# Main loop rescheduled: q/k normalisation moved ahead of the v convolution, z gate taken inside the first delta pair, stream slots redistributed

A Trainium2 kernel in raw Bass, reviewed for correctness before it was run.

## The reference

~~~python
import math
import jax, jax.numpy as jnp
from jax import lax
import numpy as np
D_MODEL = 2048
BATCH = 1
SEQ = 256
DEPTH = 1
CONV_DIM = D_MODEL
CONV_WIDTH = 3
GDN_K_HEADS = 16
GDN_V_HEADS = 32
GDN_K_DIM = D_MODEL // GDN_K_HEADS
GDN_V_DIM = D_MODEL // GDN_V_HEADS
GDN_QK_WIDTH = GDN_K_HEADS * GDN_K_DIM
GDN_V_WIDTH = GDN_V_HEADS * GDN_V_DIM
GDN_CONV_WIDTH = 4
GDN_CHUNK = 64
FOX_HEADS = 16
FOX_DIM = D_MODEL // FOX_HEADS
FOX_WIDTH = FOX_HEADS * FOX_DIM
Q_BLOCK = 128
D_FF = 4 * D_MODEL
LN_EPS = 1e-5
NORM_EPS = 1e-6
DEEPNORM_ALPHA = (2 * DEPTH) ** 0.25
DEEPNORM_BETA = (8 * DEPTH) ** -0.25
SPLIT_SIZES = (CONV_DIM, CONV_DIM, CONV_DIM,
               GDN_QK_WIDTH, GDN_QK_WIDTH, GDN_V_WIDTH, GDN_V_WIDTH,
               GDN_V_HEADS, GDN_V_HEADS,
               FOX_WIDTH, FOX_WIDTH, FOX_WIDTH, FOX_HEADS,
               D_MODEL, D_MODEL, D_MODEL)
IN_WIDTH = sum(SPLIT_SIZES)
kernel_name = 'hybrid_conv_gdn_fox_gated_merge_deepnorm_adaln'
def layer_norm(x, g, b):
    xf = x.astype(jnp.float32)
    mu = jnp.mean(xf, axis=-1, keepdims=True)
    var = jnp.mean(jnp.square(xf - mu), axis=-1, keepdims=True)
    return ((xf - mu) * lax.rsqrt(var + LN_EPS) * g + b).astype(x.dtype)
def causal_depthwise_conv(x, w):
    width = w.shape[0]
    seq = x.shape[1]
    xp = jnp.pad(x, ((0, 0), (width - 1, 0), (0, 0)))
    out = xp[:, 0:seq] * w[0]
    for i in range(1, width):
        out = out + xp[:, i:i + seq] * w[i]
    return out
def l2_normalize(t):
    tf = t.astype(jnp.float32)
    return tf * lax.rsqrt(jnp.sum(tf * tf, axis=-1, keepdims=True) + NORM_EPS)
def short_conv_branch(b_gate, c_gate, h, conv_w):
    return b_gate * causal_depthwise_conv(c_gate * h, conv_w)
def chunked_gated_delta_rule(q, k, v, beta, g):
    bsz, seq, heads, dk = q.shape
    dv = v.shape[-1]
    n_chunks = seq // GDN_CHUNK
    def chunks(t):
        t = t.reshape((bsz, n_chunks, GDN_CHUNK, heads) + t.shape[3:])
        return jnp.moveaxis(t, 3, 1)
    q = chunks(q) * (dk ** -0.5)
    k = chunks(k)
    v = chunks(v)
    beta = chunks(beta)
    g = jnp.cumsum(chunks(g), axis=-1)
    tril = jnp.tril(jnp.ones((GDN_CHUNK, GDN_CHUNK), dtype=bool))
    strict = jnp.tril(jnp.ones((GDN_CHUNK, GDN_CHUNK), dtype=bool), k=-1)
    decay = jnp.exp(jnp.where(tril, g[..., :, None] - g[..., None, :], -jnp.inf))
    k_beta = k * beta[..., None]
    lower = jnp.where(strict, jnp.einsum('bhncd,bhnsd->bhncs', k_beta, k) * decay, 0.0)
    eye = jnp.eye(GDN_CHUNK, dtype=lower.dtype)
    rhs = jnp.concatenate([v * beta[..., None], k_beta * jnp.exp(g)[..., None]], axis=-1)
    sol = lax.linalg.triangular_solve(lower + eye, rhs, left_side=True, lower=True, unit_diagonal=True)
    u = sol[..., :dv]
    w = sol[..., dv:]
    intra = jnp.where(tril, jnp.einsum('bhncd,bhnsd->bhncs', q, k) * decay, 0.0)
    q_decay = q * jnp.exp(g)[..., None]
    k_state = k * jnp.exp(g[..., -1:] - g)[..., None]
    chunk_decay = jnp.exp(g[..., -1])
    def step(state, xs):
        u_i, w_i, qd_i, intra_i, ks_i, cd_i = xs
        v_new = u_i - jnp.einsum('bhck,bhkv->bhcv', w_i, state)
        o_i = jnp.einsum('bhck,bhkv->bhcv', qd_i, state) + jnp.einsum('bhcs,bhsv->bhcv', intra_i, v_new)
        state = state * cd_i[..., None, None] + jnp.einsum('bhck,bhcv->bhkv', ks_i, v_new)
        return state, o_i
    xs = tuple(jnp.moveaxis(t, 2, 0) for t in (u, w, q_decay, intra, k_state, chunk_decay))
    state0 = jnp.zeros((bsz, heads, dk, dv), jnp.float32)
    _, o = lax.scan(step, state0, xs)
    return jnp.transpose(o, (1, 0, 3, 2, 4)).reshape(bsz, seq, heads, dv)
def gated_deltanet_branch(q, k, v, z, b_logit, a_logit, conv_w, a_log, dt_bias, norm_w):
    bsz, seq, _ = q.shape
    qkv = jax.nn.silu(causal_depthwise_conv(jnp.concatenate([q, k, v], axis=-1), conv_w))
    q, k, v = jnp.split(qkv, [GDN_QK_WIDTH, 2 * GDN_QK_WIDTH], axis=-1)
    rep = GDN_V_HEADS // GDN_K_HEADS
    q = jnp.repeat(l2_normalize(q.reshape(bsz, seq, GDN_K_HEADS, GDN_K_DIM)), rep, axis=2)
    k = jnp.repeat(l2_normalize(k.reshape(bsz, seq, GDN_K_HEADS, GDN_K_DIM)), rep, axis=2)
    v = v.reshape(bsz, seq, GDN_V_HEADS, GDN_V_DIM).astype(jnp.float32)
    beta = jax.nn.sigmoid(b_logit.astype(jnp.float32))
    g = -jnp.exp(a_log.astype(jnp.float32)) * jax.nn.softplus(a_logit.astype(jnp.float32) + dt_bias.astype(jnp.float32))
    o = chunked_gated_delta_rule(q, k, v, beta, g)
    o = o * lax.rsqrt(jnp.mean(o * o, axis=-1, keepdims=True) + NORM_EPS) * norm_w
    o = o * jax.nn.silu(z.reshape(bsz, seq, GDN_V_HEADS, GDN_V_DIM).astype(jnp.float32))
    return o.reshape(bsz, seq, GDN_V_WIDTH).astype(z.dtype)
def forgetting_attention_branch(q, k, v, f_logit, f_bias):
    bsz, seq, _ = q.shape
    def heads(t):
        return t.reshape(bsz, seq, FOX_HEADS, FOX_DIM).transpose(0, 2, 1, 3)
    q, k, v = heads(q), heads(k), heads(v)
    log_f = jax.nn.log_sigmoid(f_logit.astype(jnp.float32) + f_bias.astype(jnp.float32))
    cum = jnp.cumsum(log_f, axis=1).transpose(0, 2, 1)
    scale = FOX_DIM ** -0.5
    outs = []
    for blk in range(seq // Q_BLOCK):
        q0, q1 = blk * Q_BLOCK, (blk + 1) * Q_BLOCK
        s = jnp.einsum('bhqd,bhkd->bhqk', q[:, :, q0:q1], k[:, :, :q1],
                       preferred_element_type=jnp.float32) * scale
        s = s + cum[:, :, q0:q1, None] - cum[:, :, None, :q1]
        causal = (q0 + jnp.arange(Q_BLOCK))[:, None] >= jnp.arange(q1)[None, :]
        p = jax.nn.softmax(jnp.where(causal, s, -jnp.inf), axis=-1)
        outs.append(jnp.einsum('bhqk,bhkd->bhqd', p.astype(v.dtype), v[:, :, :q1]))
    o = jnp.concatenate(outs, axis=2)
    return o.transpose(0, 2, 1, 3).reshape(bsz, seq, FOX_WIDTH)
def setup_inputs(seed: int = 0) -> dict:
    key = jax.random.key(seed)
    ks = jax.random.split(key, 24)
    f32 = jnp.float32
    def nrm(k, shape, scale):
        return jax.random.normal(k, shape, f32) * scale
    x = nrm(ks[0], (BATCH, SEQ, D_MODEL), 1.0)
    c = nrm(ks[1], (BATCH, D_MODEL), 1.0)
    w_ada = nrm(ks[2], (DEPTH, D_MODEL, 6 * D_MODEL), 0.5 * D_MODEL ** -0.5)
    b_ada = nrm(ks[3], (DEPTH, 6 * D_MODEL), 0.02)
    w_in = nrm(ks[4], (DEPTH, D_MODEL, IN_WIDTH), D_MODEL ** -0.5)
    conv_w = nrm(ks[5], (DEPTH, CONV_WIDTH, CONV_DIM), CONV_WIDTH ** -0.5)
    gdn_conv_w = nrm(ks[6], (DEPTH, GDN_CONV_WIDTH, 2 * GDN_QK_WIDTH + GDN_V_WIDTH), GDN_CONV_WIDTH ** -0.5)
    gdn_a_log = jnp.log(jax.random.uniform(ks[7], (DEPTH, GDN_V_HEADS), f32, 1.0, 16.0))
    dt = jnp.exp(jax.random.uniform(ks[8], (DEPTH, GDN_V_HEADS), f32, math.log(1e-3), math.log(1e-1)))
    gdn_dt_bias = dt + jnp.log(-jnp.expm1(-dt))
    gdn_norm_w = 1.0 + nrm(ks[9], (DEPTH, GDN_V_DIM), 0.02)
    fox_f_bias = jax.random.uniform(ks[10], (DEPTH, FOX_HEADS), f32, 1.0, 4.0)
    w_branch_a = nrm(ks[11], (DEPTH, CONV_DIM, D_MODEL), DEEPNORM_BETA * CONV_DIM ** -0.5)
    w_branch_b = nrm(ks[12], (DEPTH, GDN_V_WIDTH, D_MODEL), DEEPNORM_BETA * GDN_V_WIDTH ** -0.5)
    w_branch_c = nrm(ks[13], (DEPTH, FOX_WIDTH, D_MODEL), DEEPNORM_BETA * FOX_WIDTH ** -0.5)
    w_o = nrm(ks[14], (DEPTH, D_MODEL, D_MODEL), DEEPNORM_BETA * D_MODEL ** -0.5)
    ln1_g = 1.0 + nrm(ks[15], (DEPTH, D_MODEL), 0.02)
    ln1_b = nrm(ks[16], (DEPTH, D_MODEL), 0.02)
    w_ff1 = nrm(ks[17], (DEPTH, D_MODEL, D_FF), D_MODEL ** -0.5)
    w_ff2 = nrm(ks[18], (DEPTH, D_FF, D_MODEL), DEEPNORM_BETA * D_FF ** -0.5)
    ln2_g = 1.0 + nrm(ks[19], (DEPTH, D_MODEL), 0.02)
    ln2_b = nrm(ks[20], (DEPTH, D_MODEL), 0.02)
    return {'x': x, 'c': c, 'w_ada': w_ada, 'b_ada': b_ada, 'w_in': w_in, 'conv_w': conv_w,
            'gdn_conv_w': gdn_conv_w, 'gdn_a_log': gdn_a_log, 'gdn_dt_bias': gdn_dt_bias,
            'gdn_norm_w': gdn_norm_w, 'fox_f_bias': fox_f_bias, 'w_branch_a': w_branch_a,
            'w_branch_b': w_branch_b, 'w_branch_c': w_branch_c, 'w_o': w_o, 'ln1_g': ln1_g,
            'ln1_b': ln1_b, 'w_ff1': w_ff1, 'w_ff2': w_ff2, 'ln2_g': ln2_g, 'ln2_b': ln2_b}
def reference(x, c, w_ada, b_ada, w_in, conv_w, gdn_conv_w, gdn_a_log, gdn_dt_bias, gdn_norm_w,
              fox_f_bias, w_branch_a, w_branch_b, w_branch_c, w_o, ln1_g, ln1_b, w_ff1, w_ff2,
              ln2_g, ln2_b):
    split_points = np.cumsum(SPLIT_SIZES)[:-1].tolist()
    c_act = jax.nn.silu(c)
    for l in range(DEPTH):
        mod = c_act @ w_ada[l] + b_ada[l]
        shift1, scale1, gate1, shift2, scale2, gate2 = jnp.split(mod[:, None, :], 6, axis=-1)
        u = x * (1 + scale1) + shift1
        (cb, cc, ch, gq, gk, gv, gz, gb, ga, fq, fk, fv, ff, ma, mb, mc) = jnp.split(
            u @ w_in[l], split_points, axis=-1)
        y_a = short_conv_branch(cb, cc, ch, conv_w[l])
        y_b = gated_deltanet_branch(gq, gk, gv, gz, gb, ga, gdn_conv_w[l], gdn_a_log[l],
                                    gdn_dt_bias[l], gdn_norm_w[l])
        y_c = forgetting_attention_branch(fq, fk, fv, ff, fox_f_bias[l])
        merged = (jax.nn.sigmoid(ma) * (y_a @ w_branch_a[l])
                  + jax.nn.sigmoid(mb) * (y_b @ w_branch_b[l])
                  + jax.nn.sigmoid(mc) * (y_c @ w_branch_c[l]))
        x = layer_norm(DEEPNORM_ALPHA * x + gate1 * (merged @ w_o[l]), ln1_g[l], ln1_b[l])
        u = x * (1 + scale2) + shift2
        h = jnp.square(jax.nn.relu(u @ w_ff1[l]))
        x = layer_norm(DEEPNORM_ALPHA * x + gate2 * (h @ w_ff2[l]), ln2_g[l], ln2_b[l])
    return x
_drawn_inputs = setup_inputs
def setup_inputs(seed=0):
    import zlib
    import numpy as np
    out = dict(_drawn_inputs(seed))
    spreads = {}
    factors = {'b_ada': 3.296,
     'gdn_a_log': 8.0,
     'gdn_dt_bias': 5.622,
     'gdn_norm_w': 64.0,
     'fox_f_bias': 50.088,
     'ln1_g': 2.731,
     'ln1_b': 2.889,
     'ln2_g': 8.485,
     'ln2_b': 8.362,
     'w_branch_c': 2.789}
    for name, (base, spread) in spreads.items():
        noise = np.random.default_rng([zlib.crc32(name.encode()), seed]).standard_normal(out[name].shape)
        drawn = base * np.exp(spread * noise) if base else spread * noise
        out[name] = __import__('jax').numpy.asarray(drawn.astype(out[name].dtype))
    for name, factor in factors.items():
        out[name] = (out[name] * factor).astype(out[name].dtype)
    return out
~~~

## The kernel before

This version passed the check below.

Parts that the change does not touch are left out, as marked.

~~~python
import concourse.bass as bass
from concourse import mybir
from contextlib import ExitStack
import math
F32 = mybir.dt.float32
F32R = mybir.dt.float32r
ALU = mybir.AluOpType
ACT = mybir.ActivationFunctionType
P = 128
S = 256
MT = S // P
D = 2048
KT = D // P
NC = 512
NCH = D // NC
BPC = NC // P
UK = 2
UPJ = KT // UK
RAWS = 4
PARTS = 4
LEAD = 3
DFF = 4 * D
VH = 32
DV = D // VH
CH = 64
NCK = S // CH
FH = 16
KPC = BPC
VPC = NC // DV
PAIRS = KPC // 2
LEVELS = 5
TAPS_A, TAPS_G = 3, 4
LN_EPS, NORM_EPS = 1e-5, 1e-6
LOG_TERMS = 8
ALPHA = 2.0 ** 0.25
BIG = 1e30
NMOD = 6 * NCH
NMOD_FIRST = 2 * NCH
OFF_CB, OFF_CC, OFF_CH = 0, D, 2 * D
OFF_GQ, OFF_GK, OFF_GV, OFF_GZ = 3 * D, 4 * D, 5 * D, 6 * D
OFF_BA = 7 * D
OFF_FQ = 7 * D + 2 * VH
OFF_FK, OFF_FV, OFF_F = OFF_FQ + D, OFF_FQ + 2 * D, OFF_FQ + 3 * D
OFF_MA = OFF_F + FH
NSM = 2 * VH + FH
MAIN_JOBS = (OFF_GQ, OFF_GK, OFF_GV, OFF_GZ, OFF_FQ, OFF_FK, OFF_FV, OFF_CC, OFF_CH, OFF_CB)
J_GQ, J_GK, J_GV, J_GZ, J_FQ, J_FK, J_FV, J_CC, J_CH, J_CB = range(10)
MAIN_UNITS = len(MAIN_JOBS) * UPJ
MODS = (NMOD - NMOD_FIRST) // NCH
MAIN_RAW = MAIN_UNITS + MODS * UPJ
MOD_START = 9
R_MAIN = NMOD_FIRST * UPJ
R_MERGE = R_MAIN + NCH * MAIN_RAW
R_OUT = R_MERGE + 3 * NCH * 2 * UPJ
R_FF = R_OUT + NCH * UPJ
J_MERGE = NCH * len(MAIN_JOBS)
J_OUT = J_MERGE + 3 * NCH * 2
J_FF = J_OUT + NCH
FFQ = DFF // D
FF_JOBS = 2 * NCH
# ... lines 61 to 101 left out
def layer_program(nc, x, c, w_ada, b_ada, w_in, conv_w, gdn_conv_w, gdn_a_log, gdn_dt_bias,
# ... lines 103 to 105 left out
    with ctx:
# ... lines 107 to 152 left out
        QC = sb("QC", [P, BPC, S])
        KC = sb("KC", [P, BPC, S])
        VC = sb("VC", [P, BPC, S])
        FV = VC[:, :, :].rearrange("p (m b) s -> p m (b s)", m=MT)
        SZ = sb("SZ", [P, MT, NC])
        ktok = sb("ktok", [P, MT, NC])
        vtok = sb("vtok", [P, MT, NC])
        FQ = sb("FQ", [P, BPC, S])
        FK = sb("FK", [P, BPC, S])
        X = [dict() for _ in range(2)]
# ... lines 163 to 173 left out
        SC = sb("SC", [P, KPC, 3 * P], at=at0)
        BI = sb("BI", [P, KPC, 3 * P], at=at0 + 4 * KPC * 3 * P)
        PT = sb("PT", [P, KPC, 3 * P], at=at0 + 8 * KPC * 3 * P)
# ... lines 177 to 202 left out
        acc = [ctx.enter_context(nc.psum_tensor(f"acc{p}", [P, MT, NC], F32)) for p in range(2)]
        bank = [ctx.enter_context(nc.psum_tensor(f"bank{p}", [P, NC], F32)) for p in range(4)]
        def signal(name, per=1):
            return Signal(ctx.enter_context(nc.semaphore(name)), per)
# ... lines 207 to 210 left out
        own = {n: ctx.enter_context(nc.semaphore(f"{n}_order")) for n in ("act", "dve", "pool")}
# ... lines 212 to 214 left out
        N = {}
# ... lines 216 to 271 left out
        def _(sp):
            sp.dma_start(rows[0:6 * KT, 0, :], b_ada[0].rearrange("(r p) -> r p", p=P)).then_inc(p_in.sem, 16)
            taps = gdn_conv_w[0].rearrange("w (r p) -> (w r) p", p=P)
            for h in range(2):
                sp.dma_start(rows[0:96, 1 + h, :], taps[96 * h:96 * h + 96, :]).then_inc(p_in.sem, 16)
            sp.dma_start(rows[0:TAPS_A * KT, 3, :], conv_w[0].rearrange("w (r p) -> (w r) p", p=P)).then_inc(p_in.sem, 16)
            sp.dma_start(rows[0:KT, 4, :], c[0].rearrange("(r p) -> r p", p=P)).then_inc(p_in.sem, 16)
            for at, n, src in ((0, VH, gdn_a_log), (VH, VH, gdn_dt_bias), (2 * VH, FH, fox_f_bias)):
                sp.dma_start(gpar[:, at:at + n], src[0].partition_broadcast(P)).then_inc(p_in.sem, 16)
            sp.dma_start(norm_w[:, :], gdn_norm_w[0].partition_broadcast(P)).then_inc(p_in.sem, 16)
            def load(r, rl, src, k0, col):
                if not isinstance(col, int):
                    col = sp.snap(col)
# ... lines 285 to 329 left out
        def _(pool):
# ... lines 331 to 366 left out
            with pool.Fori(0, NCH) as i:
# ... lines 368 to 418 left out
                for m in range(MT):
                    z = SZ[:, m, :].rearrange("p (h d) -> p h d", d=DV)
                    o.do(g.tensor_tensor(z, z, nw, ALU.mult))
                o.after()
                wait("rms_used", 1)
                for m in range(MT):
                    o.do(g.tensor_tensor(vtok[:, m, :], vtok[:, m, :], SZ[:, m, :], ALU.mult), N["yb_tok"], m + 1)
                fence(pool, "pool", i, 6, o)
                o.end(NCH)
# ... lines 428 to 432 left out
        def _(act):
            o = Order(act, own["act"])
            a = nc.scalar
            def activate(dst, src, func, name=None, k=None, **kw):
                o.do(a.activation(dst, src, func, **kw), N[name] if name else None, k)
            def hi_unit(n, u, r, rl):
                act.wait_ge(raw_ready[rl % RAWS].sem, r)
# ... lines 440 to 457 left out
            activate(flat(cwa), bank[0][:, 288:336], ACT.Copy)
            activate(c_act[:, :], bank[0][:, 336:336 + KT], ACT.Silu, "rows_in", 1)
            o.end()
            meet(act, "act", 1, o)
            o.begin(0, 60)
            act.wait_ge(N["mod_first"].sem, NMOD_FIRST + 1)
            for k in range(KT):
                if k % 2 == 0:
                    act.wait_ge(N["x_turned"].sem, k // 2 + 1)
                activate(uT[:, k, :], bank[k // 2 % 4][:, (k % 2) * S:(k % 2 + 1) * S], ACT.Identity,
                         "u_made", k + 1, scale=mod[:, KT + k:KT + k + 1], bias=mod[:, k:k + 1])
            o.after()
            for k in range(4):
# ... lines 471 to 473 left out
            activate(flat(sm), bank[0][:, 0:MT * NSM], ACT.Copy, "small_in", 1)
            activate(gpar[:, 0:VH], gpar[:, 0:VH], ACT.Exp)
            act.wait_ge(N["small_neg"].sem, 1)
            activate(flat(sm), flat(sm), ACT.Exp, "small_exp", 1)
            act.wait_ge(N["small_sp"].sem, 1)
            activate(heads[:, 2, :, :], sm2[:, :, 0:VH], ACT.Exp, scale=-1.0)
            act.wait_ge(N["sums_done"].sem, 1)
            decay_sums = bank[1][:, 0:MT * VH].rearrange("p (m h) -> p m h", m=MT)
            activate(heads[:, 0, :, :], decay_sums, ACT.Copy)
            activate(heads[:, 1, :, :], decay_sums, ACT.Exp)
            activate(flat(cd), bank[2][:, 0:NCK * VH], ACT.Exp)
            activate(flat(fcum), bank[3][:, 0:MT * FH], ACT.Copy, "sums_in", 1)
            act.wait_ge(N["decay_left"].sem, 1)
            activate(heads[:, 4, :, :], heads[:, 4, :, :], ACT.Exp)
            o.end()
            meet(act, "act", 3, o)
            for u in range(LEAD):
                hi_unit(u, u, 16 * ((R_MAIN + u) // RAWS + 1), u)
            with act.Fori(0, NCH) as i:
                o.begin(i, 90)
                count = [0]
                next_slot = slots(i, MAIN_UNITS, 0, MAIN_RAW, R_MAIN, raw_place, count)
                def wait(name, k):
                    act.wait_ge(N[name].sem, N[name].value(i, k))
                def until(job):
                    while count[0] < (job + 1) * KT:
                        next_slot()
                def take_job(job, dst, func=ACT.Copy):
                    until(job)
                    job_wait(act, i * len(MAIN_JOBS) + job)
                    o.do_count(a.activation(dst, acc[job % 2][:, :, :], func),
                               acc_free[job % 2].sem, i * (len(MAIN_JOBS) // 2) + (job // 2 + 2))
                fence(act, "act", i, 1, o)
                for k, job in enumerate((J_GQ, J_GK, J_GV)):
                    if k:
                        wait("turned", k)
                    take_job(job, stage[:, :, :])
                    next_slot()
                    next_slot()
                    next_slot()
                    dst = (QC, KC, VC)[k]
                    wait("conv_made", k + 1)
                    activate(dst[:, :, :], dst[:, :, :], ACT.Silu, "silu_made", k + 1)
                for n in range(4):
                    src = (QC, KC)[n // 2][:, 2 * (n % 2):2 * (n % 2) + 2, :]
                    activate(norm_tmp[n], src.rearrange("p a b -> p (a b)"), ACT.Square, *(("sq_made", 1) if n == 3 else ()))
                next_slot(4)
                wait("ssq_done", 1)
                for n in range(4):
                    activate(norm_tmp[n], bank[n][:, :], ACT.Ln, bias=eps_b[:, 0:1])
                next_slot(2)
                o.after()
                for n in range(4):
                    kw = dict(bias=eps_b[:, 1:2]) if n < 2 else {}
                    activate(norm_tmp[n], norm_tmp[n], ACT.Exp, *(("rn_made", 1) if n == 3 else ()), scale=-0.5, **kw)
                next_slot(4)
                wait("tok_done", 1)
                for m in range(MT):
                    activate(ktok[:, m, :], bank[m][:, :], ACT.Copy, *(("k_tok_in", 1) if m else ()))
                next_slot(2)
                take_job(J_GZ, SZ[:, :, :], ACT.Silu)
                fence(act, "act", i, 2, o)
                next_slot()
                def delta_pair(pair):
                    fence(act, "act", i, 3 + pair, o)
                    next_slot()
                    for e in range(2):
                        k = 2 * pair + e
                        wait("d_made", k + 1)
                        activate(X[e]["V"][:, :, :], X[e]["V"][:, :, :], ACT.Exp, "decay_made", k + 1)
                    next_slot(2)
                    for e in range(2):
                        k = 2 * pair + e
                        wait("low_turned", k + 1)
                        for q in range(4):
                            t, r = divmod(q, 2)
                            activate(X[e]["L"][:, q, :], bank[e][:, q * P:(q + 1) * P], ACT.Copy,
                                     *(("l_made", k + 1) if q == 3 else ()),
                                     scale=cur[:, 2, t, 2 * k + r:2 * k + r + 1])
                    next_slot(5)
                    for e in range(2):
                        k = 2 * pair + e
                        wait("t1_turned", k + 1)
                        activate(flat(X[e]["TT"]), bank[2 + e][:, :], ACT.Copy, "tt1_made", k + 1)
                    next_slot()
                    for l in range(LEVELS):
                        for e in range(2):
                            n = pair * 2 * LEVELS + 2 * l + e + 1
                            wait("v_done", n)
                            activate(flat(X[e]["V"]), bank[e][:, :], ACT.Copy, "v_made", n)
                        next_slot()
                        next_slot()
                    for e in range(2):
                        k = 2 * pair + e
                        wait("wt_done", k + 1)
                        activate(flat(X[e]["WT"]), bank[e][:, :], ACT.Copy, "wt_made", k + 1)
                    next_slot(2)
                    for j in range(NCK):
                        t, h = divmod(j, 2)
                        rows_ = slice(CH * h, CH * h + CH)
                        for e in range(2):
                            k = 2 * pair + e
                            n = pair * 2 * NCK + 2 * j + e + 1
                            wait("qs_done", n)
                            if j:
                                wait("o_made", n - 2)
                            for r in range(2):
                                activate(X[e]["O1"][rows_, r * DV:(r + 1) * DV],
                                         bank[2 + e][rows_, P + r * DV:P + (r + 1) * DV],
                                         ACT.Copy, *(("o1_made", n) if r else ()),
                                         scale=cur[rows_, 1, t, 2 * k + r:2 * k + r + 1])
                        next_slot()
                        next_slot()
                delta_pair(0)
                for n, job in enumerate((J_FQ, J_FK)):
                    if n:
                        wait("f_turned", n)
                    take_job(job, stage[:, :, :])
                    next_slot()
                    next_slot()
                delta_pair(1)
                take_job(J_FV, FV)
                fence(act, "act", i, 5, o)
                next_slot(2)
                wait("rms_in", 1)
                activate(rms[:, :], rms[:, :], ACT.Ln, bias=eps_b[:, 0:1], scale=1.0 / DV)
                o.after()
                activate(rms[:, :], rms[:, :], ACT.Exp, "rms_out", 1, scale=-0.5)
                next_slot(7)
                wait("fmax_made", 1)
                for f in range(KPC):
                    for t in range(MT):
                        s_ = SC[:, f, t * P:(1 + 2 * t) * P]
                        activate(s_, s_, ACT.Exp, bias=fmax[:, 0, MT * f + t:MT * f + t + 1],
                                 accum_out=fmax[:, 1, MT * f + t:MT * f + t + 1])
                o.after()
# ... lines 610 to 616 left out
                next_slot(2)
                take_job(J_CC, stage[:, :, :])
                next_slot()
                wait("prob_turned", 1)
# ... lines 621 to 624 left out
                for n, job in ((1, J_CH), (2, J_CB)):
                    wait("c_turned", n)
                    take_job(job, stage[:, :, :])
                    next_slot(2)
                assert count[0] >= 2 * MAIN_UNITS
                slots_made.append(count[0])
                o.end(NCH)
            meet(act, "act", 4, o)
            def hi_split(dst, src, name, first):
                for n in range(4):
                    activate(dst[:, 4 * n:4 * n + 4, :], src[:, 4 * n:4 * n + 4, :], ACT.Copy, name, first + n)
            for b in range(3):
                o.begin(0, 10)
                if b:
                    job_wait(act, J_MERGE + 2 * NCH * b - 1)
                hi_split(z_hi, yT[b], "y_hi", 4 * b + 1)
                o.do(a.activation(rms[:, 0:1], eps_b[:, 0:1], ACT.Copy))
                o.end()
                with act.Fori(0, NCH) as i:
# ... lines 644 to 654 left out
                    while count[0] < 4 * UPJ:
                        next_slot()
                    o.do(a.activation(rms[:, 0:1], eps_b[:, 0:1], ACT.Copy))
                    o.end(NCH)
            meet(act, "act", 5, o)
# ... lines 660 to 670 left out
            gate_rows(0)
            activate(rms[:, 0:1], eps_b[:, 0:1], ACT.Copy)
            o.end()
            with act.Fori(0, NCH // 2) as i:
# ... lines 675 to 678 left out
            def ln_scale(which):
                for m in range(MT):
                    act.wait_ge(N["ln_var"].sem, which * MT + m + 1)
                    activate(rstd[:, m:m + 1], aggr[:, m, 1:2], ACT.Ln, bias=eps_b[:, 2:3])
                    o.after()
                    activate(rstd[:, m:m + 1], rstd[:, m:m + 1], ACT.Exp, "ln_rstd", which * MT + m + 1, scale=-0.5)
            o.begin(0, 60)
            ln_scale(0)
# ... lines 687 to 729 left out
            ln_scale(1)
            o.do(a.activation(rms[:, 0:1], eps_b[:, 0:1], ACT.Copy))
            o.end()
        @block.vector
        def _(dve):
            o = Order(dve, own["dve"])
            v = nc.vector
            def tt(dst, in0, in1, op, name=None, k=None):
                o.do(v.tensor_tensor(dst, in0, in1, op), N[name] if name else None, k)
            def ts(dst, in0, s1, s2, op0, op1=ALU.bypass, name=None, k=None):
                o.do(v.tensor_scalar(dst, in0, s1, s2, op0, op1), N[name] if name else None, k)
            def stt(dst, in0, scalar, in1, op0, op1, name=None, k=None):
                o.do(v.scalar_tensor_tensor(dst, in0, scalar, in1, op0, op1), N[name] if name else None, k)
            def copy(dst, src, name=None, k=None):
                o.do(v.tensor_copy(dst, src), N[name] if name else None, k)
            def lo_unit(n, u, rl):
                dve.wait_ge(hi_ready.sem, n + 1)
# ... lines 747 to 751 left out
            def mod_unit(m, r, rl, into):
                dve.wait_ge(raw_ready[rl % RAWS].sem, r)
                for q in range(UK):
                    k = UK * m + q
                    src = raw[:, rl % RAWS, q, :]
                    o.after()
                    if k == 0:
                        ts(into, src, c_act[:, 0:1], None, ALU.mult)
                    else:
                        stt(into, src, c_act[:, k:k + 1], into, ALU.mult, ALU.add)
                o.after()
                dve.sem_inc(raw_free.sem, 1)
# ... lines 764 to 786 left out
            with dve.Fori(0, NMOD_FIRST) as i:
# ... lines 788 to 792 left out
                dve.wait_ge(N["mcol_first"].sem, i + 1)
                tt(mod[:, bass.ds(i * BPC, BPC)], bank[0][:, 0:BPC], bada[:, bass.ds(i * BPC, BPC)], ALU.add)
                o.end(NMOD_FIRST)
                dve.sem_inc(N["mod_first"].sem, 1)
            o.begin(0, 40)
            ts(mod[:, KT:2 * KT], mod[:, KT:2 * KT], 1.0, None, ALU.add, name="mod_first", k=NMOD_FIRST + 1)
            for k in range(4):
                dve.wait_ge(N["u_hi_made"].sem, k + 1)
                tt(u_lo[:, 4 * k:4 * k + 4, :], uT[:, 4 * k:4 * k + 4, :], u_hi[:, 4 * k:4 * k + 4, :], ALU.subtract, "u_lo_made", k + 1)
            meet(dve, "dve", 2, o)
            dve.wait_ge(N["small_in"].sem, 1)
            def both(t):
                return t.unsqueeze(1).broadcast_to([P, MT, t.shape[1]])
            ts(sm2[:, :, 0:VH], sm[:, :, 0:VH], -1.0, None, ALU.mult)
            tt(sm2[:, :, VH:2 * VH], sm[:, :, VH:2 * VH], both(gpar[:, VH:2 * VH]), ALU.add)
            stt(sm2[:, :, 2 * VH:NSM], sm[:, :, 2 * VH:NSM], -1.0, both(gpar[:, 2 * VH:2 * VH + FH]), ALU.mult, ALU.subtract)
            o.after()
            ts(flat(sm), flat(sm2), -1.0, None, ALU.mult)
            o.after()
            tt(flat(sm), flat(sm), flat(sm2), ALU.min, "small_neg", 1)
            dve.wait_ge(N["small_exp"].sem, 1)
            ts(flat(log_s), flat(sm), 2.0, None, ALU.add)
            o.after()
            o.do(v.reciprocal(flat(log_s), flat(log_s)))
            o.after()
            tt(flat(log_s), flat(log_s), flat(sm), ALU.mult)
            o.after()
            tt(flat(log_s2), flat(log_s), flat(log_s), ALU.mult)
            o.after()
            ts(flat(sm), flat(log_s2), 1.0 / (2 * LOG_TERMS + 1), None, ALU.mult)
# ... lines 823 to 826 left out
            stt(flat(sm), flat(sm), 1.0, flat(log_s), ALU.add, ALU.mult)
            o.after()
            ts(flat(sm), flat(sm), 2.0, None, ALU.mult)
            o.after()
            stt(flat(sm2), flat(sm2), 0.0, flat(sm), ALU.max, ALU.add, "small_sp", 1)
            o.after()
            stt(sm2[:, :, VH:2 * VH], sm2[:, :, VH:2 * VH], -1.0, both(gpar[:, 0:VH]), ALU.mult, ALU.mult)
            ts(sm2[:, :, 2 * VH:NSM], sm2[:, :, 2 * VH:NSM], -1.0, None, ALU.mult)
            o.after()
            dve.sem_inc(N["logs_made"].sem, 1)
            dve.wait_ge(N["sums_in"].sem, 1)
            tt(heads[:, 3, :, :], heads[:, 2, :, :], heads[:, 1, :, :], ALU.mult)
            tt(heads[:, 4, :, :], bank[1][:, MT * VH:2 * MT * VH].rearrange("p (m h) -> p m h", m=MT), heads[:, 0, :, :],
               ALU.subtract, "decay_left", 1)
            o.end()
            meet(dve, "dve", 3, o)
            for u in range(LEAD):
                lo_unit(u, u, u)
            with dve.Fori(0, NCH) as i:
                o.begin(i, 400)
                count = [0]
                next_slot = slots(i, MAIN_UNITS, 0, MAIN_RAW, R_MAIN, raw_place, count)
                def wait(name, k):
                    dve.wait_ge(N[name].sem, N[name].value(i, k))
                def until(job):
                    while count[0] < (job + 1) * KT:
                        next_slot()
                def taps(dst, srcs, w, ntap, sig_name, sig_k):
                    for n in range(ntap):
                        o.after()
                        for b in range(BPC):
                            tap = ntap - 1 - n
                            last = n == ntap - 1 and b == BPC - 1
                            args = (sig_name, sig_k) if last else (None, None)
                            if n == 0:
                                ts(dst[:, b, :], srcs(b), w(b, tap), None, ALU.mult, name=args[0], k=args[1])
                            else:
                                stt(dst[:, b, n:S], srcs(b)[:, 0:S - n], w(b, tap), dst[:, b, n:S], ALU.mult, ALU.add, *args)
                def mod_columns(n):
                    wait("mcol_done", n + 1)
                    at = i * (MODS * BPC) + (NMOD_FIRST + n) * BPC
                    tt(mod[:, bass.ds(at, BPC)], bank[0][:, 0:BPC], bada[:, bass.ds(at, BPC)], ALU.add, "mod_made", n + 1)
                def halves(n):
                    return lambda b: bank[n + b // 2][:, (b % 2) * S:(b % 2 + 1) * S]
                fence(dve, "dve", i, 1, o)
                copy(cur[:, :, :, :].rearrange("p a m h -> p (a m) h"),
                     heads[:, :, :, :].rearrange("p a m h -> p (a m) h")[:, :, bass.ds(i * VPC, VPC)])
                copy(cur_cd[:, :, :], cd[:, :, bass.ds(i * VPC, VPC)])
                copy(cur_f[:, :, :], fcum[:, :, bass.ds(i * KPC, KPC)])
                for s in range(3):
                    copy(cur_cwg[:, s, :, :], cwg[:, :, bass.ds(i * BPC + s * KT, BPC)])
                copy(cur_cwa[:, :, :], cwa[:, :, bass.ds(i * BPC, BPC)])
                for k, job in enumerate((J_GQ, J_GK, J_GV)):
                    until(job)
                    next_slot()
                    next_slot()
                    wait("turned", k + 1)
                    taps((QC, KC, VC)[k], halves(2 * (k % 2)), lambda b, tap: cur_cwg[:, k, tap, b:b + 1], TAPS_G, "conv_made", k + 1)
                    next_slot()
                next_slot(7)
                wait("rn_made", 1)
                for n in range(4):
                    src = (QC, KC)[n // 2][:, 2 * (n % 2):2 * (n % 2) + 2, :].rearrange("p a b -> p (a b)")
                    tt(src, src, norm_tmp[n], ALU.mult, *(("qk_made", 1) if n == 3 else ()))
                next_slot(4)
                wait("tok_done", 2)
                for m in range(MT):
                    copy(vtok[:, m, :], bank[2 + m][:, :], *(("v_tok_in", 1) if m else ()))
                next_slot(2)
                fence(dve, "dve", i, 2, o)
                mod_columns(0)
                next_slot()
                def delta_pair(pair):
                    fence(dve, "dve", i, 3 + pair, o)
                    next_slot()
                    for e in range(2):
                        k = 2 * pair + e
                        wait("gb_done", k + 1)
                        for q in range(4):
                            t, r = divmod(q, 2)
                            ts(X[e]["V"][:, q, :], bank[2 + e][:, q * P:(q + 1) * P], cur[:, 0, t, 2 * k + r:2 * k + r + 1],
                               0.0, ALU.subtract, ALU.min, *(("d_made", k + 1) if q == 3 else ()))
                    for e in range(2):
                        k = 2 * pair + e
                        wait("kk_done", k + 1)
                        wait("decay_made", k + 1)
                        def over_heads(lo):
                            a = bank[e][:, lo:lo + MT * P].rearrange("p (t c) -> p t c", t=MT)
                            return a.unsqueeze(2).broadcast_to([P, MT, 2, P])
                        four = lambda t: t[:, :, :].rearrange("p (t r) c -> p t r c", r=2)
                        tt(four(X[e]["KB"]), over_heads(0), four(X[e]["V"]), ALU.mult, "low_made", k + 1)
                        tt(four(X[e]["IT"]), over_heads(MT * P), four(X[e]["V"]), ALU.mult, "it_made", k + 1)
                    next_slot(4)
                    for e in range(2):
                        k = 2 * pair + e
                        wait("b_made", pair * 2 * (LEVELS + 1) + e + 1)
                        tt(X[e]["T"][:, :, :], ident[:, :].unsqueeze(1).broadcast_to([P, 4, P]), X[e]["B"][:, :, :],
                           ALU.subtract, "t1_made", k + 1)
                    next_slot(4)
                    for l in range(LEVELS):
                        next_slot()
                        for e in range(2):
# ... lines 929 to 933 left out
                            dst = halves_of(X[e]["TT"], l, 1)
                            tt(dst, dst, d_halves(e, 0, l), ALU.subtract, "tt_made", n)
                            if l < LEVELS - 1:
                                n = pair * 2 * (LEVELS - 1) + 2 * l + e + 1
                                dst = halves_of(X[e]["T"], l, 0)
                                tt(dst, dst, d_halves(e, 1, l), ALU.subtract, "t_made", n)
                        next_slot()
                    for e in range(2):
# ... lines 942 to 946 left out
                    for j in range(NCK):
# ... lines 948 to 950 left out
                        for e in range(2):
                            x_ = X[e]
                            wait("ws_done", first + e)
                            tt(x_["VN"][rw, :], x_["UU"][rw, 2 * t:2 * t + 2, :].rearrange("p a b -> p (a b)"),
                               bank[e][rw, 0:P], ALU.subtract)
                        o.after()
                        for e in range(2):
                            k = 2 * pair + e
                            x_ = X[e]
                            tt(x_["VS"][rw, :].rearrange("p (a b) -> p a b", a=2), x_["VN"][rw, :].rearrange("p (a b) -> p a b", a=2),
                               cur[rw, 4, t, 2 * k:2 * k + 2].unsqueeze(2).broadcast_to([CH, 2, DV]), ALU.mult, "vs_made", first + e)
                        next_slot()
# ... lines 963 to 970 left out
                        for e in range(2):
                            k = 2 * pair + e
                            wait("in_done", first + e)
                            wait("o1_made", first + e)
                            tt(vtok[rw, t, k * P:(k + 1) * P], X[e]["O1"][rw, :], bank[e][rw, P:2 * P], ALU.add, "o_made", first + e)
                        next_slot()
                delta_pair(0)
# ... lines 978 to 1002 left out
                for m in range(MT):
                    o3 = vtok[:, m, :].rearrange("p (h d) -> p h d", d=DV)
                    tt(o3, o3, rms[:, m * VPC:(m + 1) * VPC].unsqueeze(2).broadcast_to([P, VPC, DV]), ALU.mult, *(("rms_used", 1) if m else ()))
                next_slot(2)
                wait("scores_done", 1)
# ... lines 1008 to 1128 left out
            with dve.Fori(0, FFQ) as i:
# ... lines 1130 to 1132 left out
                for j in range(NCH):
# ... lines 1134 to 1138 left out
                    for h in range(2):
                        tt(z_lo[:, 4 * j + 2 * h:4 * j + 2 * h + 2, :].rearrange("p a b -> p (a b)"), bank[2 * (j % 2) + h][:, :],
                           z_hi[:, 4 * j + 2 * h:4 * j + 2 * h + 2, :].rearrange("p a b -> p (a b)"), ALU.subtract, "h_lo", 2 * j + h + 1)
                for j in range(NCH, FF_JOBS):
# ... lines 1143 to 1148 left out
                o.after()
                copy(rstd[:, 0:1], eps_b[:, 0:1])
                o.end(FFQ)
            meet(dve, "dve", 7, o)
            o.begin(0, 60)
            tt(xr[:, :, :], merged[:, :, :], gate_b[:, :].unsqueeze(1).broadcast_to([P, MT, D]), ALU.mult)
            o.after()
            stt(xr[:, :, :], x1[:, :, :], ALPHA, xr[:, :, :], ALU.mult, ALU.add)
# ... lines 1157 to 1160 left out
        def _(pe):
            t_ = nc.tensor
            def mm(dst, lhsT, rhs, start=True, stop=True):
                return t_.matmul(dst, lhsT, rhs, start=start, stop=stop)
            def turn(dst, src):
                return t_.transpose(dst, src, ident[:, :])
            def k_tile(n, u, q, dst, j, left):
                k = UK * (u % UPJ) + q
# ... lines 1169 to 1204 left out
            with pe.Fori(0, NMOD_FIRST) as i:
                pe.wait_ge(N["macc_first"].sem, i + 1)
                pe.wait_ge(N["mod_first"].sem, i)
                for b in range(BPC):
                    last = mm(bank[0][:, b:b + 1], macc[:, 0, b * P:(b + 1) * P], ones[:, 0:1])
                last.then_inc(N["mcol_first"].sem, 1)
            pe.wait_ge(N["mod_first"].sem, NMOD_FIRST)
# ... lines 1212 to 1233 left out
            mm(bank[3][:, 0:FH], upper[:, :], sm2[:, 0, 2 * VH:NSM])
            mm(bank[3][:, FH:2 * FH], ones[:, :], sm2[:, 0, 2 * VH:NSM], True, False)
            mm(bank[3][:, FH:2 * FH], upper[:, :], sm2[:, 1, 2 * VH:NSM], False, True).then_inc(N["sums_done"].sem, 1)
            meet(pe, "pe", 3)
            with pe.Fori(0, NCH) as i:
                count = [0]
                next_slot = slots(i, MAIN_UNITS, 0, count, lambda job, s: (u_hi, u_lo))
                def wait(name, k):
                    pe.wait_ge(N[name].sem, N[name].value(i, k))
                def until(job):
                    while count[0] < (job + 1) * KT:
                        next_slot()
                def wait_taken(job):
                    pe.wait_ge(acc_free[job % 2].sem, i * (len(MAIN_JOBS) // 2) + (job // 2 + 2))
                def turn_stage(b0, name, k):
                    for b in range(BPC):
                        for m in range(MT):
                            last = turn(bank[b0 + b // 2][:, (b % 2) * S + m * P:(b % 2) * S + (m + 1) * P],
                                        stage[:, m, b * P:(b + 1) * P])
                    last.then_inc(N[name].sem, 1)
                def mod_columns(n):
                    wait("macc_ready", n + 1)
                    for b in range(BPC):
                        last = mm(bank[0][:, b:b + 1], macc[:, n % 2, b * P:(b + 1) * P], ones[:, 0:1])
                    last.then_inc(N["mcol_done"].sem, 1)
                fence(pe, "pe", i, 1)
                for k, job in enumerate((J_GQ, J_GK, J_GV)):
                    until(job)
                    next_slot()
                    wait_taken(job)
                    if k == 2:
                        wait("conv_made", 1)
                    turn_stage(2 * (k % 2), "turned", k + 1)
                    next_slot(2)
                next_slot(3)
                wait("sq_made", 1)
                wait("conv_made", 3)
                for n in range(4):
                    last = mm(bank[n][:, :], ones[:, :], norm_tmp[n])
                last.then_inc(N["ssq_done"].sem, 1)
                next_slot(7)
                wait("qk_made", 1)
                wait("silu_made", 3)
                for b in range(BPC):
                    for m in range(MT):
                        last = turn(bank[m][:, b * P:(b + 1) * P], KC[:, b, m * P:(m + 1) * P])
                last.then_inc(N["tok_done"].sem, 1)
                for b in range(BPC):
                    for m in range(MT):
                        last = turn(bank[2 + m][:, b * P:(b + 1) * P], VC[:, b, m * P:(m + 1) * P])
                last.then_inc(N["tok_done"].sem, 1)
                next_slot(3)
                fence(pe, "pe", i, 2)
                mod_columns(0)
                next_slot()
                def delta_pair(pair):
                    wait("mod_made", pair + 1)
                    fence(pe, "pe", i, 3 + pair)
                    for e in range(2):
                        k = 2 * pair + e
                        for q in range(4):
                            t, r = divmod(q, 2)
                            g_col = cur[:, 0, t, 2 * k + r:2 * k + r + 1].broadcast_to([P, P])
                            last = turn(bank[2 + e][:, q * P:(q + 1) * P], g_col)
                        last.then_inc(N["gb_done"].sem, 1)
                        for t in range(MT):
                            ts_ = slice(t * P, (t + 1) * P)
                            mm(bank[e][:, t * P:(t + 1) * P], KC[:, k, ts_], KC[:, k, ts_])
                            last = mm(bank[e][:, (MT + t) * P:(MT + t + 1) * P], KC[:, k, ts_], QC[:, k, ts_])
                        last.then_inc(N["kk_done"].sem, 1)
                    next_slot(3)
# ... lines 1305 to 1359 left out
                    for j in range(NCK):
# ... lines 1361 to 1363 left out
                        for e in range(2):
# ... lines 1365 to 1376 left out
                            last.then_inc(N["ws_done"].sem, 1)
                            mm(bank[2 + e][rw, P:2 * P], QC[:, k, j * CH:(j + 1) * CH], x_["ST"][:, :]).then_inc(N["qs_done"].sem, 1)
                        next_slot()
                        for e in range(2):
# ... lines 1381 to 1531 left out
_INPUTS = ["x", "c", "w_ada", "b_ada", "w_in", "conv_w", "gdn_conv_w", "gdn_a_log", "gdn_dt_bias",
           "gdn_norm_w", "fox_f_bias", "w_branch_a", "w_branch_b", "w_branch_c", "w_o", "ln1_g", "ln1_b",
           "w_ff1", "w_ff2", "ln2_g", "ln2_b"]
def kernel(**inputs):
# ... lines 1536 to 1540 left out
    for name in _INPUTS:
        arrays[f"in_{name}"] = np.ascontiguousarray(inputs[name])
        args.append(nc.dram_tensor(f"in_{name}", arrays[f"in_{name}"].shape, F32, kind="ExternalInput").ap())
    out = nc.dram_tensor("out_dram", (1, S, D), F32, kind="ExternalOutput").ap()
# ... lines 1545 to 1547 left out
~~~

## The change

The change hides the q/k L2-normalisation behind the streamed projection. Squares, sums and reciprocal roots now run as soon as the k convolution is ready, while the v job is still streaming. The vector engine gives a stream slot after every tap of the q, k and v convolutions, and the scalar engine runs seven slots ahead before it waits for a convolution. Taking the z job is moved into the first delta pair, where the scalar engine has spare time, and waits and slot counts are adjusted on all engines to match.

~~~diff
--- before.py
+++ after.py
@@ -507,32 +507,30 @@
                 for k, job in enumerate((J_GQ, J_GK, J_GV)):
                     if k:
                         wait("turned", k)
                     take_job(job, stage[:, :, :])
-                    next_slot()
-                    next_slot()
-                    next_slot()
+                    next_slot(7)
                     dst = (QC, KC, VC)[k]
                     wait("conv_made", k + 1)
                     activate(dst[:, :, :], dst[:, :, :], ACT.Silu, "silu_made", k + 1)
-                for n in range(4):
-                    src = (QC, KC)[n // 2][:, 2 * (n % 2):2 * (n % 2) + 2, :]
-                    activate(norm_tmp[n], src.rearrange("p a b -> p (a b)"), ACT.Square, *(("sq_made", 1) if n == 3 else ()))
-                next_slot(4)
-                wait("ssq_done", 1)
-                for n in range(4):
-                    activate(norm_tmp[n], bank[n][:, :], ACT.Ln, bias=eps_b[:, 0:1])
-                next_slot(2)
-                o.after()
-                for n in range(4):
-                    kw = dict(bias=eps_b[:, 1:2]) if n < 2 else {}
-                    activate(norm_tmp[n], norm_tmp[n], ACT.Exp, *(("rn_made", 1) if n == 3 else ()), scale=-0.5, **kw)
-                next_slot(4)
+                    if k == 1:
+                        for n in range(4):
+                            src = (QC, KC)[n // 2][:, 2 * (n % 2):2 * (n % 2) + 2, :]
+                            activate(norm_tmp[n], src.rearrange("p a b -> p (a b)"), ACT.Square, *(("sq_made", 1) if n == 3 else ()))
+                        next_slot(2)
+                        wait("ssq_done", 1)
+                        for n in range(4):
+                            activate(norm_tmp[n], bank[n][:, :], ACT.Ln, bias=eps_b[:, 0:1])
+                        next_slot(2)
+                        o.after()
+                        for n in range(4):
+                            kw = dict(bias=eps_b[:, 1:2]) if n < 2 else {}
+                            activate(norm_tmp[n], norm_tmp[n], ACT.Exp, *(("rn_made", 1) if n == 3 else ()), scale=-0.5, **kw)
+                next_slot(3)
                 wait("tok_done", 1)
                 for m in range(MT):
                     activate(ktok[:, m, :], bank[m][:, :], ACT.Copy, *(("k_tok_in", 1) if m else ()))
                 next_slot(2)
-                take_job(J_GZ, SZ[:, :, :], ACT.Silu)
                 fence(act, "act", i, 2, o)
                 next_slot()
                 def delta_pair(pair):
                     fence(act, "act", i, 3 + pair, o)
@@ -549,9 +547,12 @@
                             t, r = divmod(q, 2)
                             activate(X[e]["L"][:, q, :], bank[e][:, q * P:(q + 1) * P], ACT.Copy,
                                      *(("l_made", k + 1) if q == 3 else ()),
                                      scale=cur[:, 2, t, 2 * k + r:2 * k + r + 1])
-                    next_slot(5)
+                    next_slot(2)
+                    if pair == 0:
+                        take_job(J_GZ, SZ[:, :, :], ACT.Silu)
+                    next_slot(3)
                     for e in range(2):
                         k = 2 * pair + e
                         wait("t1_turned", k + 1)
                         activate(flat(X[e]["TT"]), bank[2 + e][:, :], ACT.Copy, "tt1_made", k + 1)
@@ -850,9 +851,9 @@
                     dve.wait_ge(N[name].sem, N[name].value(i, k))
                 def until(job):
                     while count[0] < (job + 1) * KT:
                         next_slot()
-                def taps(dst, srcs, w, ntap, sig_name, sig_k):
+                def taps(dst, srcs, w, ntap, sig_name, sig_k, between=0):
                     for n in range(ntap):
                         o.after()
                         for b in range(BPC):
                             tap = ntap - 1 - n
@@ -861,8 +862,9 @@
                             if n == 0:
                                 ts(dst[:, b, :], srcs(b), w(b, tap), None, ALU.mult, name=args[0], k=args[1])
                             else:
                                 stt(dst[:, b, n:S], srcs(b)[:, 0:S - n], w(b, tap), dst[:, b, n:S], ALU.mult, ALU.add, *args)
+                        next_slot(between)
                 def mod_columns(n):
                     wait("mcol_done", n + 1)
                     at = i * (MODS * BPC) + (NMOD_FIRST + n) * BPC
                     tt(mod[:, bass.ds(at, BPC)], bank[0][:, 0:BPC], bada[:, bass.ds(at, BPC)], ALU.add, "mod_made", n + 1)
@@ -880,15 +882,15 @@
                     until(job)
                     next_slot()
                     next_slot()
                     wait("turned", k + 1)
-                    taps((QC, KC, VC)[k], halves(2 * (k % 2)), lambda b, tap: cur_cwg[:, k, tap, b:b + 1], TAPS_G, "conv_made", k + 1)
-                    next_slot()
-                next_slot(7)
-                wait("rn_made", 1)
-                for n in range(4):
-                    src = (QC, KC)[n // 2][:, 2 * (n % 2):2 * (n % 2) + 2, :].rearrange("p a b -> p (a b)")
-                    tt(src, src, norm_tmp[n], ALU.mult, *(("qk_made", 1) if n == 3 else ()))
+                    taps((QC, KC, VC)[k], halves(2 * (k % 2)), lambda b, tap: cur_cwg[:, k, tap, b:b + 1], TAPS_G, "conv_made", k + 1, 1)
+                    if k == 1:
+                        next_slot(7)
+                        wait("rn_made", 1)
+                        for n in range(4):
+                            src = (QC, KC)[n // 2][:, 2 * (n % 2):2 * (n % 2) + 2, :].rearrange("p a b -> p (a b)")
+                            tt(src, src, norm_tmp[n], ALU.mult, *(("qk_made", 1) if n == 3 else ()))
                 next_slot(4)
                 wait("tok_done", 2)
                 for m in range(MT):
                     copy(vtok[:, m, :], bank[2 + m][:, :], *(("v_tok_in", 1) if m else ()))
@@ -1261,19 +1263,21 @@
                     until(job)
                     next_slot()
                     wait_taken(job)
                     if k == 2:
-                        wait("conv_made", 1)
+                        wait("rn_made", 1)
                     turn_stage(2 * (k % 2), "turned", k + 1)
                     next_slot(2)
-                next_slot(3)
-                wait("sq_made", 1)
+                    if k == 1:
+                        next_slot(6)
+                        wait("sq_made", 1)
+                        wait("conv_made", 2)
+                        for n in range(4):
+                            last = mm(bank[n][:, :], ones[:, :], norm_tmp[n])
+                        last.then_inc(N["ssq_done"].sem, 1)
+                next_slot(6)
+                wait("qk_made", 1)
                 wait("conv_made", 3)
-                for n in range(4):
-                    last = mm(bank[n][:, :], ones[:, :], norm_tmp[n])
-                last.then_inc(N["ssq_done"].sem, 1)
-                next_slot(7)
-                wait("qk_made", 1)
                 wait("silu_made", 3)
                 for b in range(BPC):
                     for m in range(MT):
                         last = turn(bank[m][:, b * P:(b + 1) * P], KC[:, b, m * P:(m + 1) * P])
~~~

## The check

The check is the build for the chip, then a run in the instruction-level simulator with its race detector on. The run must end, and the outputs must be finite and agree with the reference within bounds. The ways it can end:

A. it passes
B. a data race: two accesses to the same memory (SBUF, PSUM or DRAM) that nothing orders, a PSUM bank conflict among them
C. a semaphore race: a wait that different increments can meet, or an increment or clear that is not ordered with a wait and can change what the wait sees
D. deadlock or hang: instructions wait on each other for ever, whether the build finds the cycle, the simulator stops, or the run times out
E. NaN or inf turns up in an output or on the way
F. wrong values: finite, but they differ from the reference by more than the check allows
G. a read of memory that was never written or still holds another tile's data, or an access out of bounds
H. the build refuses the kernel: no space, an operand or instruction that the hardware rules do not allow, or a check of the builder such as low-precision accumulation
I. the chip stops the program with an error

## The review, before the run

**Slot counts.** Each job is 16 slots, and `LEAD` lets PE run about six slots past DVE. ACT can pass slot c only once PE is near c.
- ACT now counts 16, 23, 32, 39, 41, 43, 48, 55, 58, 60 to fence 2.
- DVE counts 18, 22, 34, 38, 45, 50, 54, 58, 60.
- PE counts 17, 19, 33, 35, 41, 49, 51, 57, 60.

All three meet fence 2 at 60, where they were at 64 before.

The tight waits close:
- `conv_made` 2 leaves DVE at 37, and ACT has already made 39 slots.
- PE reaches 41 before it waits for `sq_made`, and that needs only DVE 36.
- `rn_made` leaves ACT at 43. DVE's slots up to 45 need ACT slot 44, which ACT reaches on its way to 48 without waiting for DVE's multiply.
- PE makes 57 slots before `wait("qk_made", 1)`, and `qk_made` depends only on `rn_made`.

No cycle found here. `mod_columns(0)` now comes at DVE slot 60. With `MOD_START = 9` and 32 modulation units spread over 80 main units, the first eight should end before slot 60. The placement code is not shown, so a small doubt remains.

**acc banks.** z is job 3, in `acc[1]`. PE has made 64 slots after its `kk_done` block, so ACT's `job_wait` inside `delta_pair(0)` can be met. Job 5 needs `acc[1]` only at slot 80. The order of takes, and so the `acc_free` values, is unchanged.

**PSUM banks 0–3.** The sums overwrite all four after `wait("conv_made", 2)`, so both convolutions have read them. The v turn into banks 0 and 1 waits for `rn_made`. That follows ACT's `Ln` reads through `o.after()`. The token transposes wait for `conv_made` 3 and `qk_made`. Safe.

**SZ.** It is now written between fences 3 and 4. Pool multiplies it at the end of the trip, just before fence 6. Ordered.

**stage, QC, VC.** `take_job(J_GV)` waits for `turned` 2. QC's Silu is complete before its Square, because ACT waited for `conv_made` 2. That wait follows PE's `turned` 2, which follows the GK take that ACT issued after the Silu.

**norm_tmp.** Square then `Ln` is ordered through `sq_made` and `ssq_done`. `Ln` then `Exp` has `o.after()`. DVE's multiply waits for `rn_made`. Its placement in SBUF is not shown.

**KC on ACT: least trust.** In trip k = 1 ACT issues `activate(dst[:, :, :], dst[:, :, :], ACT.Silu, "silu_made", k + 1)` with `dst = KC`. The four Squares follow at once. Squares n = 2 and 3 read `KC[:, 0:2]` and `KC[:, 2:4]`, two instructions after the Silu that writes KC. No `o.after()`, wait or slot stands between them. `o.do` receives an activation already emitted, so it has no chance to put a wait in front of it.

Before the change the v iteration stood between them. ACT waited for `conv_made` 3, which follows the v turn, which follows `acc_free` from a take issued after KC's Silu. That chain ordered the pair implicitly, and the move removed it.

Program order on one engine is not treated as enough in this kernel. `o.after()` separates `Ln` from `Exp` on `rms` and `norm_tmp`, `uT` from `u_hi`, and convolution taps four instructions apart. The Trainium skill, "VectorE: DVE Perf Modes", reports stale same-engine read-after-write without a semaphore, including a ScalarE accumulator result read as the next op's scale. The race detector should report KC in trip 0. An `o.after()` before the Squares would close it.

**Numerics.** The arithmetic is unchanged.

Chances: A 14%, B 74%, C 1%, D 7%, E 1%, F 1%, G 1%, H 1%, I 0%.

Forecast: B

## The result

The version failed with a data race.

~~~text
RaceCondition: Single-core race (core 0)
READ(KC_85) without proper synchronization with prior op WRITE(KC_85) which is Activation instruction #59, but this READ is only synchronized with Activation instructions through #57.
Prior Instruction I-3001 : ACT Activation wait:S[conv_made]>=R[Activation_tmp_2998] out=[dt.float32@KC_85_set:[[1024, 128], [1, 1024]]] in=[dt.float32@KC_85_set:[[1024, 128], [1, 1024]], 0, 1, 0] func=ActivationFunctionType.Silu  update:S[silu_made]++1
Current Instruction I-3004 : ACT Activation out=[dt.float32@T0_97_set:[[512, 128], [1, 512]]] in=[dt.float32@KC_85_set:[[1024, 128], [1, 512]], 0, 1, 0] func=ActivationFunctionType.Square  update:S[act_order]++1
~~~

## The repair

A later version passed the same check. Against the failing version:

~~~diff
--- before.py
+++ after.py
@@ -507,18 +507,19 @@
                 for k, job in enumerate((J_GQ, J_GK, J_GV)):
                     if k:
                         wait("turned", k)
                     take_job(job, stage[:, :, :])
                     next_slot(7)
                     dst = (QC, KC, VC)[k]
                     wait("conv_made", k + 1)
                     activate(dst[:, :, :], dst[:, :, :], ACT.Silu, "silu_made", k + 1)
                     if k == 1:
+                        o.after()
                         for n in range(4):
                             src = (QC, KC)[n // 2][:, 2 * (n % 2):2 * (n % 2) + 2, :]
                             activate(norm_tmp[n], src.rearrange("p a b -> p (a b)"), ACT.Square, *(("sq_made", 1) if n == 3 else ()))
                         next_slot(2)
                         wait("ssq_done", 1)
                         for n in range(4):
                             activate(norm_tmp[n], bank[n][:, :], ACT.Ln, bias=eps_b[:, 0:1])
                         next_slot(2)
                         o.after()
~~~

## Why

**The fault.** The k loop of the scalar engine now issues, in iteration `k == 1`:

- `activate(dst[:, :, :], dst[:, :, :], ACT.Silu, "silu_made", k + 1)` with `dst = KC`;
- the four Squares, of which n = 0 and 1 read `QC`, and n = 2 and 3 read `KC[:, 0:2]` and `KC[:, 2:4]`.

No wait, `o.after()` or stream slot stands between the Silu and the Squares. The Silu signals `silu_made`, but no scalar-engine line printed above waits for that semaphore.

**The message.** The prior operation is I-3001, the Silu on `KC_85`, carrying `S[conv_made]` as its wait and `S[silu_made]++1` as its update. Only iteration k = 1 has `KC` as its destination. The current operation is I-3004, a Square that reads 512 elements per partition from the start of `KC_85`.

Counting in code order, I-3002 and I-3003 fit n = 0 and n = 1, and I-3004 is n = 2. I-3004 prints no wait of its own. The read is "only synchronized with Activation instructions through #57", while the write is #59.

The Squares on `QC` raise no complaint. `QC`'s Silu comes before the J_GK take. The take's `acc_free` increment reaches the PE in `wait_taken`, then DVE through `turned`, and returns to ACT through `conv_made`.

**Why the version before passed.** The Squares stood after the whole loop. Between `KC`'s Silu and the Squares, ACT took J_GV and waited for `conv_made` 3. That value follows the v turn on the PE, which follows `wait_taken` for J_GV, whose increment comes from an activation issued after `KC`'s Silu. This chain orders the pair, and no printed scalar-engine line between them is an `o.after()`. Moving the Squares into iteration 1 put them ahead of the chain.

**The repair.** One line, `o.after()`, goes in front of the Squares. The body of `Order` is left out, but the kernel puts the same call between other dependent pairs on one engine, such as `Ln` and `Exp` on `norm_tmp`. Judged by that use and by the passing run, it makes ACT wait for its own earlier work, so the Silu's write is complete before any Square reads `KC`. That orders the data, so it is a cure and does not merely silence the check. It also covers n = 3, which has the same dependence and is not named in the message.

**Lines that have nothing to do with it.** These are unchanged between the failing and the passing version:

- the slot counts, `next_slot(7)` included;
- the J_GZ take inside `delta_pair(0)`;
- the `between` argument of `taps`;
- the vector-engine multiply under `k == 1`;
- the PE's new waits for `rn_made` and `conv_made` 2, and its moved wait for `qk_made`.

**Not settled.** The message does not give the trip of the outer `Fori`. Which activation is #57, and through which semaphore ACT learned of it, cannot be told from the lines printed.

## On a chip

Harm is possible but not shown. The Trainium skill, "VectorE: DVE Perf Modes", reports stale same-engine reads after writes without a semaphore, a ScalarE accumulator output used as the next op's scale among them, but for the Vector engine it also says that one intervening op removed the effect. Here two Squares of 512 elements lie between the Silu and the first `KC` read, so the read may well come out right in practice, though nothing shown guarantees it for ScalarE.

## The review in hindsight

The review chose the right letter and named the pair that the tool reported. The deciding step was to ask what had ordered the two instructions in their old places: "Before the change the v iteration stood between them." It followed that order through `acc_free` and `conv_made` 3, and saw that the move removed it. It also looked for an `o.after()` between the new neighbours and found none, and the fix it named is the line the repair adds.

Two small points are unconfirmed or miscounted. It wrote that the detector "should report KC in trip 0", and the message names no trip. It also placed the Squares on `KC` "two instructions after the Silu that writes KC", while n = 2 is the third activation after it, with the two `QC` Squares between. Neither affects the conclusion.

## What to carry to other kernels

When a block moves earlier on its own engine, list every buffer it reads and find the last write to each in the new order, writes by the same engine included. Then ask what ordered that pair in the old place: a wait met along the way on another engine's signal may have done it silently. Here program order on the scalar engine alone did not satisfy the race detector, so a dependent pair on that engine that no other chain of waits orders needs a wait on completion or an explicit drain.
